# A change to a kernel

A Trainium2 kernel in Tile. Each change is traced through the code before it is run; then its result is given, and at the end why.

## The inputs

From the reference program:

~~~python
D_MODEL = 1024
BATCH = 1
SEQ = 1024
DEPTH = 1
CTX_LEN = 256
GRID_W = 64
RET_HEADS = 4
RET_DK = 128
RET_DV = 128
RET_QK = RET_HEADS * RET_DK
RET_V = RET_HEADS * RET_DV
DIFF_HEADS = 4
DIFF_HD = 64
DIFF_DV = 2 * DIFF_HD
DIFF_QK = DIFF_HEADS * 2 * DIFF_HD
DIFF_V = DIFF_HEADS * DIFF_DV
MIX_WIDTH = RET_V + DIFF_V
IN_COLS = 2 * RET_QK + 2 * RET_V + 2 * DIFF_QK + DIFF_V
D_FF = 2816
CONV_WIDTH = 3
CHUNK = 128
Q_BLOCK = 128
ROPE_BASE = 10000.0
EPS = 1e-6
GN_EPS = 1e-5
N_MOD = 6
kernel_name = "hybrid_retention_diffattn_dit_layer"
_drawn_inputs = setup_inputs
def setup_inputs(seed: int = 0) -> dict:
    key = jax.random.key(seed)
    ks = jax.random.split(key, 20)
    f32 = jnp.float32
    D = D_MODEL
    a = 5.0 + jnp.arange(RET_HEADS, dtype=f32)
    base_logit = jnp.log(2.0 ** a - 1.0)
    return {
        "x": jax.random.normal(ks[0], (BATCH, SEQ, D), f32),
        "c": jax.random.normal(ks[1], (BATCH, D), f32),
        "ctx": jax.random.normal(ks[2], (BATCH, CTX_LEN, D), f32),
        "c_ctx": jax.random.normal(ks[3], (D,), f32),
        "w_mod": jax.random.normal(ks[4], (DEPTH, D, N_MOD * D), f32) * (0.5 * D ** -0.5),
        "b_mod": jax.random.normal(ks[5], (DEPTH, N_MOD * D), f32) * 0.02,
        "norm1_g": 1.0 + 0.02 * jax.random.normal(ks[6], (DEPTH, D), f32),
        "w_in": jax.random.normal(ks[7], (DEPTH, D, IN_COLS), f32) * D ** -0.5,
        "ret_decay_logit": base_logit[None, None, :] + 0.1 * jax.random.normal(ks[8], (DEPTH, 2, RET_HEADS), f32),
        "ret_gn_g": 1.0 + 0.02 * jax.random.normal(ks[9], (DEPTH, 2, RET_V), f32),
        "diff_lambda": 0.1 * jax.random.normal(ks[10], (DEPTH, 4, DIFF_HD), f32),
        "diff_subln_g": 1.0 + 0.02 * jax.random.normal(ks[11], (DEPTH, DIFF_V), f32),
        "w_out": jax.random.normal(ks[12], (DEPTH, MIX_WIDTH, D), f32) * MIX_WIDTH ** -0.5,
        "norm2_g": 1.0 + 0.02 * jax.random.normal(ks[13], (DEPTH, D), f32),
        "w_up": jax.random.normal(ks[14], (DEPTH, D, 2 * D_FF), f32) * D ** -0.5,
        "conv_w": jax.random.normal(ks[15], (DEPTH, CONV_WIDTH, 2 * D_FF), f32) * CONV_WIDTH ** -0.5,
        "conv_b": 0.02 * jax.random.normal(ks[16], (DEPTH, 2 * D_FF), f32),
        "w_down": jax.random.normal(ks[17], (DEPTH, D_FF, D), f32) * D_FF ** -0.5,
        "final_g": 1.0 + 0.02 * jax.random.normal(ks[18], (D,), f32),
    }
def setup_inputs(seed=0):
    import zlib
    import numpy as np
    out = dict(_drawn_inputs(seed))
    spreads = {}
    factors = {'norm1_g': 6.214,
     'ret_gn_g': 8.0,
     'diff_lambda': 5.072,
     'diff_subln_g': 8.0,
     'norm2_g': 8.0,
     'conv_b': 8.0,
     'final_g': 2.903}
    for name, (base, spread) in spreads.items():
        noise = np.random.default_rng([zlib.crc32(name.encode()), seed]).standard_normal(out[name].shape)
        drawn = base * np.exp(spread * noise) if base else spread * noise
        out[name] = __import__('jax').numpy.asarray(drawn.astype(out[name].dtype))
    for name, factor in factors.items():
        out[name] = (out[name] * factor).astype(out[name].dtype)
    return out
~~~

## The kernel

This version passes the check below. Parts that the changes do not touch are left out, as marked.

~~~python
import itertools
from contextlib import ExitStack, nullcontext
import concourse.bass as bass
import concourse.tile as tile
from concourse import mybir
from concourse._compat import with_exitstack
F32 = mybir.dt.float32
F32R = mybir.dt.float32r
BF16 = mybir.dt.bfloat16
AF = mybir.ActivationFunctionType
ALU = mybir.AluOpType
AX = mybir.AxisListType
PSUM = bass.MemoryType.PSUM
DRAM = bass.MemoryType.DRAM
P = 128
D = 1024
KD = D // P
L = 1024
NT = L // P
# ... lines 20 to 23 left out
H = 4
# ... lines 25 to 42 left out
K_Q = K_REL + 2 * H * P
K_M = K_Q + 2 * H * P
K_K = K_M + 2 * P
NCONST = K_K + 2 * H
# ... lines 47 to 54 left out
OPS = dict(S="scores", M="least", E="exp", R="ratio", C="combine", T="turn", K="turned", V="values", O="out", Q="square", f="rstd", n="norm", Y="final", h="high", l="low")
# ... lines 56 to 58 left out
def r32(ap):
    return ap.bitcast(F32)
# ... lines 61 to 77 left out
):
    nc = tc.nc
    mm = nc.tensor.matmul
    kp = ctx.enter_context(tc.tile_pool(name="kp", bufs=1))
    edge = ctx.enter_context(tc.tile_pool(name="edge", bufs=1, side="right"))
    dr = ctx.enter_context(tc.tile_pool(name="dr", bufs=1, space=DRAM))
# ... lines 84 to 90 left out
    mhalf = kp.tile([P, 32], F32, name="mhalf")
    nc.vector.memset(mhalf, -0.5)
    ones = kp.tile([P, P], F32, name="ones")
    nc.vector.memset(ones, 1.0)
    def rsqrt(out_ap, in_ap, mul, eps, n):
        nc.vector.tensor_scalar(out=out_ap, in0=in_ap, scalar1=mul, scalar2=eps, op0=ALU.mult, op1=ALU.add)
        nc.gpsimd.tensor_tensor(out=out_ap, in0=out_ap, in1=mhalf[:, :n], op=ALU.pow)
    def order_only(ins, before):
        tc.add_manual_dep(ins, before.name, mybir.DependencyInfo(mybir.DependencyClass.NoSync, mybir.DependencyReason.DATA), reason="order")
    def in_order(start, engines=FORCE):
        last = {}
        for ins in nc.cur_bb.bb.instructions[start:]:
            if ins.engine not in engines:
                continue
            if ins.engine in last:
                order_only(ins, last[ins.engine])
            last[ins.engine] = ins
    def passes(ps, lt, rt, first, last, more=False):
        lh, ll = lt
        rh, rl = rt
# ... lines 111 to 113 left out
    rk_d = [dr.tile([P, L], F32, name=f"rk{h}") for h in range(H)]
    kvg_d = [dr.tile([P, H, 3, 2, P], F32, name=f"kvg{g}") for g in range(NKT // 2)]
    mod_d = [dr.tile([8, P, P], F32, name=f"mod{i}") for i in range(4)]
    part_d = [dr.tile([16, 32, 32], F32, name=f"part{i}") for i in range(4)]
    row_d = [dr.tile([32, 32], F32, name=f"row{i}") for i in range(4)]
    dq_d = [dr.tile([64, 2, 2, L], F32, name=f"dq{h}") for h in range(H)]
    dk_d = [dr.tile([64, 2, 2, LK], F32, name=f"dk{h}") for h in range(H)]
    dv_d = dr.tile([LK, 512], F32, name="dvd")
    x1_d = [dr.tile([P, D], F32, name=f"x1d{t}") for t in range(NT)]
# ... lines 123 to 131 stand in the diff
    nlam = kp.tile([P, 1], F32, name="nlam")
    subg = kp.tile([P, 2, H], F32, name="subg")
    aload = ctx.enter_context(ExitStack())
    with ExitStack() as p1:
        pctx = p1.enter_context(ExitStack())
        first = ExitStack()
        xr = first.enter_context(tc.tile_pool(name="xr", bufs=1, side="right"))
        hp = p1.enter_context(tc.tile_pool(name="hp", bufs=1))
        psx = p1.enter_context(ExitStack())
        pst = psx.enter_context(tc.tile_pool(name="pst1", bufs=3, space=PSUM, side="right"))
# ... lines 142 to 145 left out
        banks = dict(mm=itertools.cycle([ps_b] * 3 + [ps_a] * 2))
# ... lines 147 to 150 left out
        ev = p1.enter_context(tc.tile_pool(name="ev", bufs=2))
        wp = p1.enter_context(tc.tile_pool(name="wp", bufs=5))
        hT = [[hp.tile([P, KD, 512], F32R, name=f"hT{a}{i}") for i in range(2)] for a in range(2)]
        xs0 = [xr.tile([P, D], F32, name=f"xs{t}") for t in range(4)]
# ... lines 155 to 159 left out
        def split_slice(src, pool, spare=False):
            raw = ev.tile([P, 2, 512], F32, name="raw", tag="xhl") if spare else wr.tile([P, 2, 512], F32, name="raw")
            newest_raw[:] = newest_raw[-1:] + [nc.sync.dma_start(out=raw, in_=src)]
            if spare:
                order_only(newest_raw[1].ins, newest_raw[0].ins)
            whi = pool.tile([P, 2, 512], F32R, name="whi")
            wlo = pool.tile([P, 2, 512], F32R, name="wlo")
            high_parts.append(nc.scalar.copy(whi, raw))
            low_parts.append(nc.vector.tensor_tensor(out=wlo, in0=raw, in1=r32(whi), op=ALU.subtract))
            return whi, wlo
        last_low = []
        def stream_parts(b):
            sl = []
            def more():
                kk = len(sl)
                sl.append(split_slice(w_in[b][:, 2 * kk : 2 * kk + 2, :], m2p if (b, kk) in ((5, 1), (2, 3)) else wp, (b, kk) == (4, 3)))
                if (b, kk) == (1, 3):
                    last_low.append(low_parts[-1])
            def get(k, c0, c1):
                return tuple(t[:, k % 2, c0:c1] for t in sl[k // 2])
            return get, more
        def stream_block(b):
            get, more = stream_parts(b)
            for _ in range(KD // 2):
                more()
            return get
        rp = p1.enter_context(tc.tile_pool(name="rp", bufs=1))
        late = p1.enter_context(ExitStack())
        wr = late.enter_context(tc.tile_pool(name="wr", bufs=2))
# ... lines 189 to 197 left out
        def load_kv(h, g, nm, s0):
            kv = rt.tile([P, 2, 2, P], F32, name=nm, bufs=4)
# ... lines 200 to 203 left out
        def dv_row(c):
            return dv_d[c * P : (c + 1) * P, :].rearrange("p (h e) -> p h e", h=H)
        class Pair:
            def __init__(self, n):
                self.h, self.g = divmod(n, NT // 2)
                self.k = rt.tile([P, 2, P], F32, name="rk")
# ... lines 210 to 212 left out
            def score(self):
# ... lines 214 to 216 left out
                self.qq = rt.tile(over, F32, name="qq")
                nc.gpsimd.tensor_tensor(out=self.qq, in0=q.unsqueeze(2).to_broadcast(over), in1=qd[:, self.h].unsqueeze(1).to_broadcast(over), op=ALU.mult)
# ... lines 219 to 221 left out
                self.sc = rt.tile(over, F32, name="sc")
                nc.vector.tensor_tensor(out=self.sc, in0=pc.unsqueeze(2).to_broadcast(over), in1=dec[:, self.h].unsqueeze(1).to_broadcast(over), op=ALU.mult)
            def output(self, s):
                if s == 0:
                    self.po = tr_tile([P, 2, 2, P], "po")
                for d in range(2):
                    mm(self.po[:, s, d, :], self.sc[:, s, d, :], self.v[:, s, :], start=True, stop=False)
                    mm(self.po[:, s, d, :], self.qq[:, s, d, :], states_at[self.h][d][:, 2 * self.g + s, :], start=False, stop=True)
            def squares(self):
                self.o = rt.tile([P, 2, 2, P], F32, name="o")
                nc.scalar.copy(self.o, self.po)
                jk = rt.tile([P, P], BF16, name="jk")
                self.ss = rt.tile([P, 4], F32, name="ss")
# ... lines 235 to 241 stand in the diff
                    nc.vector.scalar_tensor_tensor(out=o, in0=o, scalar=self.ss[:, i : i + 1], in1=gn[:, i % 2, self.h * P : (self.h + 1) * P], op0=ALU.mult, op1=ALU.mult)
                self.y = rt.tile([P, 2, P], F32, name="y")
                nc.gpsimd.tensor_tensor(out=self.y, in0=self.o[:, :, 0, :], in1=self.o[:, :, 1, :], op=ALU.add)
                last_y[:] = [nc.gpsimd.tensor_tensor(out=self.y, in0=self.y, in1=self.sg, op=ALU.mult)]
            def turn(self, behind=None):
                pt = tr_tile([P, 2, P], "pyt")
                for s in range(2):
                    ins = nc.tensor.transpose(pt[:, s, :], self.y[:, s, :], ident)
# ... lines 250 to 264 stand in the diff
            one = [(0, 0, (0, 1)), (1, 0, (1, 0))]
            for g in range(1, 5):
                one += [(0, g, (0, 1) if g < 4 else (0,)), (1, 5 - g, (1, 0) if g < 4 else (1,))]
            seq = [(h, *step) for h in heads for step in one]
            kvs = []
            def load_until(n):
                for i in range(len(kvs), min(n, len(seq))):
                    h, d, g, _ = seq[i]
                    kvs.append(kvs[-1] if g == 0 and d == 1 else load_kv(h, g, "kvs", 0))
            def scaled_keys(i):
                h, d = seq[i][:2]
                ks = rt.tile([P, 2, P], F32, name="ks")
                keyed.append(nc.scalar.activation(ks, kvs[i][:, 0], AF.Copy, scale=kd[:, h, d : d + 1]))
                return ks
            load_until(4)
            yield
            ahead = scaled_keys(0)
            for i, (h, d, g, cs) in enumerate(seq):
                if i % len(one) == 0:
                    states_at[h] = [rt.tile([P, NT, P], F32, name=f"S{e}") for e in range(2)]
# ... lines 285 to 289 left out
                pu = tr_tile([P, 2, P], "pu")
                for c in cs:
                    mm(pu[:, c, :], ks[:, c, :], kv[:, 1, c, :], start=True, stop=True)
                for c in cs:
                    made[d] += 1
                    k = made[d] if made[d] >= 0 else NT - 1
                    dst = states_at[h][d][:, NT - 1 - k if d else k, :]
                    if last[d] is None:
                        nc.vector.tensor_copy(dst, pu[:, c, :])
                    else:
# ... lines 300 to 310 stand in the diff
            pairs, more = {}, states((2, 3))
            for n in range(-2, n_pairs + 3):
                if n + 2 < n_pairs:
                    pairs[n + 2] = Pair(n + 2)
                if n == -2:
                    continue
                if n + 1 < n_pairs:
                    pairs[n + 1].score()
                forming = per_head <= n < 3 * per_head
                if n == per_head - 1 or forming and n % 2 == 0:
                    next(more)
                yield
                if 0 <= n < n_pairs:
                    pairs[n].output(0)
                yield
                if forming:
                    next(more)
                yield
                if n == n_pairs + 2:
                    for _ in range(4):
                        yield
                    pairs[n - 3].turn(newest[0])
                elif n >= 3:
                    pairs[n - 3].turn()
# ... lines 335 to 341 stand in the diff
                    weight_sum(last_y[0])
                if forming:
                    next(more)
                yield
                yield
        side = {"g": iter(()), "rate": 0.0, "due": 0.0}
        def tick():
            side["due"] += side["rate"]
            while side["due"] >= 1.0:
                side["due"] -= 1.0
# ... lines 352 to 357 left out
        def natural(wget, lhs, tiles, finish):
            for t in tiles:
                pt = mm_tile("pn")
                for k in range(KD):
                    ins = passes(pt, lhs(t, k), wget(k, 0, 512), k == 0, k == KD - 1)
                    tick()
                stops.append(ins)
                finish(t, pt)
        def store_to(dst, func=AF.Copy, scale=1.0, c0=0, center=False):
            def fin(t, pt):
                st = ev.tile([P, 4, P], F32, name="st")
                nc.scalar.activation(st.rearrange("p h e -> p (h e)"), pt, func, scale=scale)
                if center:
# ... lines 371 to 373 left out
                    nc.vector.tensor_tensor(out=st, in0=st, in1=mu.unsqueeze(2).to_broadcast([P, 4, P]), op=ALU.subtract)
                nc.sync.dma_start(out=dst(c0 + t), in_=st)
            return fin
        def split_store(src, dst, eng=nc.vector):
            n = src.shape[-1]
            hl = ev.tile([P, 2, 512], F32R, name="xhl")
            nc.scalar.copy(hl[:, 0, :n], src)
            eng.tensor_tensor(out=hl[:, 1, :n], in0=src, in1=r32(hl[:, 0, :n]), op=ALU.subtract)
            nc.sync.dma_start(out=dst.rearrange("p m a l -> (p m) a l"), in_=r32(hl[:, :, :n]))
        def rotated(pt, dst, rtab, blk, scale, col0, h, hf, eng=nc.vector):
            if dst is None and hf == 0:
# ... lines 385 to 387 left out
            if dst is None:
                turned_q[h, hf] = xa
            xb = ev.tile([P, 512], F32, name="xb")
            halves = [nc.scalar.activation(xb[q : q + 64, :], pt[64 - q : P - q, :], AF.Copy, scale=scale) for q in (0, 64)]
            cs, sn = rtab[hf][:, 0, :], rtab[hf][:, 1, :]
            newest_read[:] = [nc.vector.scalar_tensor_tensor(out=xa, in0=pt, scalar=scale, in1=cs, op0=ALU.mult, op1=ALU.mult)]
            turned_by = eng.tensor_tensor(out=xb, in0=xb, in1=sn, op=ALU.mult)
            if eng is nc.gpsimd:
                first_turned.append(turned_by)
            both = nc.vector.tensor_tensor(out=xa, in0=xa, in1=xb, op=ALU.add)
            rotations.append((halves, newest_read[0], both))
# ... lines 399 to 401 left out
            elif dst is not None:
                nc.sync.dma_start(out=dst[h][:, c0 : c0 + 512], in_=xa)
            return xa
        def natural_copy(xa, h, hf):
# ... lines 406 to 409 left out
            key_copies.append(nc.scalar.copy(st, pk))
            for i in range(2):
                nc.sync.dma_start(out=kvg_d[1 + 2 * hf + i][:, h, 0], in_=st[:, 2 * i : 2 * i + 2, :])
        def transposed(wget, dst, rtab, blk, scale, col0, order, nat=False, eng=nc.vector):
            todo = None
            for h, hf in order:
                pt = mm_tile("pl")
                for k in range(KD):
                    newest[:] = [passes(pt, wget(k, h * P, (h + 1) * P), tuple(hT[a][hf][:, k, :] for a in range(2)), k == 0, k == KD - 1)]
# ... lines 419 to 421 left out
                xa = rotated(pt, dst, rtab, blk, scale, col0, h, hf, eng)
# ... lines 423 to 425 left out
        def modulations2():
            def load(n):
                wt = m2p.tile([P, D], F32, name="wm2", bufs=4)
# ... lines 429 to 432 left out
            for n in range(4 * KD + 3):
                if n < 4 * KD:
                    wts.append(load(n))
                i, k = divmod(n - 3, KD)
                if k == 0 and n >= 3:
                    done, acc = acc, m2p.tile([P, D], F32, name="macc", bufs=2)
                    nc.gpsimd.memset(acc, 0.0)
                    tc.keep_in_program_order(nc.sync.dma_start(out=acc[0:1, :], in_=rows[:, R_BMOD + (2 + i) * D : R_BMOD + (3 + i) * D]))
                if n >= 3:
                    added = nc.vector.scalar_tensor_tensor(out=acc, in0=wts.pop(0), scalar=csil[:, k, 0:1], in1=acc, op0=ALU.mult, op1=ALU.add)
                    if i == 3 and k > 3:
                        late_adds.append(added)
                if k == 3 and i > 0:
                    nc.gpsimd.dma_start(out=mod_d[i - 1].rearrange("r (q b) c -> (r q) (b c)", b=KD), in_=done)
                yield
            yield
            yield
            last_mod.append(nc.gpsimd.dma_start(out=mod_d[3].rearrange("r (q b) c -> (r q) (b c)", b=KD), in_=acc))
        last_mod = []
        def column_sums(i):
            t1 = ev.tile([P, 2, 512], F32, name="t1", tag="xhl").rearrange("p a b -> p (a b)")
            load = nc.gpsimd.dma_start(out=t1.rearrange("p (r c) -> p r c", c=P), in_=mod_d[i].rearrange("r p c -> p r c"))
            order_only(load.ins, last_mod[0].ins)
# ... lines 456 to 465 left out
        by_head = [(h, hf) for h in range(H) for hf in range(2)]
        m2c = p1.enter_context(ExitStack())
        with ExitStack() as p0:
            xp = p0.enter_context(tc.tile_pool(name="xp", bufs=1))
# ... lines 470 to 481 left out
            def mod_row(d):
                rws[d] = xp.tile([P, 2 * P], F32, name="rw", bufs=2)
                nc.scalar.copy(rws[d], mods[:, d % 2])
# ... lines 485 to 491 left out
            def square(xt, col):
                sq = xp.tile([P, D], BF16, name="sq", bufs=1)
                nc.scalar.activation(sq, xt, AF.Square, accum_out=sm[:, col : col + 1])
            def power(col):
                rsqrt(sm[:, col : col + 1], sm[:, col : col + 1], 1.0 / D, EPS, 1)
            def scale(xt, col, c0=0, c1=D):
                nc.vector.tensor_scalar(out=xt[:, c0:c1], in0=xt[:, c0:c1], scalar1=sm[:, col : col + 1], scalar2=None, op0=ALU.mult)
            def modulate(tiles, d, who, hi, lo, late=False):
                n = len(tiles) * P
                pt = pst.tile([P, 512], F32, name="pt", tag="tr")
                for i, t in enumerate(tiles):
                    nc.tensor.transpose(pt[:, i * P : (i + 1) * P], t[:, d * P : (d + 1) * P], ident)
                sh = mcol[:, d, 0, who : who + 1]
                a = mcol[:, d, 1, who : who + 1]
                nc.scalar.activation(hi, pt[:, :n], AF.Identity, scale=a, bias=sh)
                tmp = xp.tile([P, 512], F32, name="tmp", bufs=2)
                if late and d == 4:
                    nc.scalar.activation(tmp[:, :n], pt[:, :n], AF.Identity, scale=a, bias=sh)
                else:
                    nc.vector.tensor_scalar(out=tmp[:, :n], in0=pt[:, :n], scalar1=a, scalar2=sh, op0=ALU.mult, op1=ALU.add)
                eng = nc.gpsimd if d % 2 and d > 1 and (d, late) != (KD - 1, True) else nc.vector
                eng.tensor_tensor(out=lo, in0=tmp[:, :n], in1=r32(hi), op=ALU.subtract)
            mods, wts, rws = mm_tile("pr").rearrange("p (a b) -> p a b", a=2), {}, {}
            part = [mm_tile("pn") for _ in range(4)]
            sl, raws, xc = [], [], []
            xs1 = [xp.tile([P, D], F32, name=f"xs1_{t}") for t in range(4)]
            def wget(k, c0, c1):
                return tuple(t[:, k % 2, c0:c1] for t in sl[k // 2])
            def w_load(kk, i0=0, i1=2, eng=nc.sync):
                if i0 == 0:
                    raws.append(wr.tile([P, 2, 512], F32, name="raw"))
                eng.dma_start(out=raws[-1][:, i0:i1], in_=w_in[6][:, 2 * kk + i0 : 2 * kk + i1, :])
            def w_split(i0=0, i1=2, only=None):
                if i0 == 0 and only is not nc.vector:
                    sl.append(tuple(wp.tile([P, 2, 512], F32R, name=nm) for nm in ("whi", "wlo")))
                hi, lo = (t[:, i0:i1] for t in sl[-1])
                raw = raws[len(sl) - 1][:, i0:i1]
                if only is not nc.vector:
                    nc.scalar.copy(hi, raw)
                if only is not nc.scalar:
# ... lines 532 to 601 left out
            for k in range(KD):
# ... lines 603 to 659 left out
                if k == 5:
# ... lines 661 to 663 left out
                    for t in range(NTC):
                        xc.append(xp.tile([P, D], F32, name="xc", tag="wt", bufs=5))
# ... lines 666 to 688 left out
            for t in (4, 5):
                pt = mm_tile("pn")
# ... lines 691 to 710 left out
        for ins, before in zip(w_copies, (-4, -3, -2, -1)):
# ... lines 712 to 715 left out
        for h in range(H):
            pt = mm_tile("pc")
# ... lines 718 to 721 left out
        with tc.tile_pool(name="rc0", bufs=1) as r0:
# ... lines 723 to 772 left out
        for added in late_adds:
# ... lines 774 to 779 left out
        rt = rtx.enter_context(tc.tile_pool(name="rt", bufs=2, side="right", reuse_waits="tile"))
# ... lines 781 to 784 left out
        order_only(rotations[-2][1].ins, low_parts[slice0].ins)
# ... lines 786 to 790 left out
        banks.update(mm=itertools.cycle([ps_a, ps_a, mm2]), tr=itertools.cycle([pst] * 3 + [tr2] * 2))
        copied_at = []
        def copied_states():
            copied_at.append(len(nc.cur_bb.bb.instructions))
            natural_copy(*last_rk)
            copied_at[:] = [nc.cur_bb.bb.instructions[copied_at[0]]]
            yield from states((0, 1))
# ... lines 798 to 800 left out
        order_only(copied_at[0], stops[first_stop].ins)
        for made_key in keyed[:2]:
            order_only(made_key.ins, rk_turned.ins)
# ... lines 804 to 813 left out
        banks["mm"] = itertools.repeat(ps_a)
# ... lines 815 to 817 left out
        n_units = NT * H
        units = {}
        class Unit:
            def __init__(self, i):
# ... lines 822 to 825 left out
                self.pa, self.p, self.pt, self.aT = {}, {}, {}, None
# ... lines 827 to 843 left out
            def turn(self, g):
                self.pt[g] = psa.tile([P, 4, P], F32, name="pt", tag="s", bufs=2)
                for i in range(min(4, NKT - 4 * g)):
                    nc.tensor.transpose(self.pt[g][:, i, :], self.p[0][:, (4 * g + i) * P : (4 * g + i + 1) * P], ident)
            def turned(self, g):
                if self.aT is None:
                    self.aT = at.tile([P, NKT, P], F32, name="aT")
                n = min(4, NKT - 4 * g)
                nc.scalar.copy(self.aT[:, 4 * g : 4 * g + n, :], self.pt[g][:, :n, :])
# ... lines 853 to 857 left out
            def out(self):
                self.o = at.tile([P, P], F32, name="oa")
                nc.scalar.copy(self.o, self.pv)
            def square(self):
                self.ss = at.tile([P, 1], F32, name="ssa")
                jk = at.tile([P, P], BF16, name="jka")
                nc.scalar.activation(jk, self.o, AF.Square, accum_out=self.ss)
                self.e = at.tile([P, 1], F32, name="e")
                nc.gpsimd.tensor_tensor(out=self.e, in0=self.s[:, 0:1], in1=self.s[:, 0:1], op=ALU.mult)
            def rstd(self):
                nc.vector.scalar_tensor_tensor(out=self.ss, in0=self.e, scalar=EPS * P, in1=self.ss, op0=ALU.mult, op1=ALU.add)
                self.pool_ins = nc.gpsimd.tensor_tensor(out=self.ss, in0=self.ss, in1=mhalf[:, :1], op=ALU.pow)
            def norm(self):
                nc.scalar.activation(self.o, self.o, AF.Copy, scale=self.ss)
            def final(self):
                self.hi, self.lo = (yT[a][self.qt // 4][:, H + self.h, self.qt % 4 * P : (self.qt % 4 + 1) * P] for a in range(2))
# ... lines 874 to 877 left out
            def low(self):
                nc.vector.scalar_tensor_tensor(out=self.lo, in0=self.py, scalar=self.gain, in1=r32(self.hi), op0=ALU.mult, op1=ALU.subtract)
# ... lines 880 to 883 left out
        def load(i):
# ... lines 885 to 894 left out
            if i == 0:
                parts = []
                for m in (1, 0):
                    parts += [q_part(a, m, m + 1, 0, 2 * P) for a in range(2)]
                    parts += [k_part(a, m, m + 1) for a in range(2)]
                parts += [q_part(a, 0, 2, 2 * P, 4 * P) for a in range(2)]
                for before, part in zip(parts, parts[1:]):
                    order_only(part.ins, before.ins)
# ... lines 903 to 917 left out
        for i in range(3):
            with tc.issue_after(last_y[0].ins):
                fore.append(load(i))
        def early():
            for u in range(3):
                units[u] = Unit(u)
                vars(units[u]).update(fore[u])
            for n in range(max(AHEAD) + 1):
                for op in AHEAD.get(n, "").split():
                    u = int(op[0]) if op[0].isdigit() else 0
                    at = len(nc.cur_bb.bb.instructions)
                    units[u].run(op[1:] if u else op)
                    made[op] = nc.cur_bb.bb.instructions[at]
                yield
# ... lines 932 to 936 left out
        order_only(made["1C"], newest_read[0].ins)
        order_only(made["R"], made["M0"])
        order_only(made["C"], made["1M0"])
        halves, read, both = rotations[-2]
        for half in halves:
            order_only(half.ins, made["E1"])
        order_only(read.ins, made["M0"])
        order_only(both.ins, made["1M1"])
        with tc.issue_after(first_turned[0].ins):
            load_values(0)
        order_only(first_turned[1].ins, last_va[0].ins)
        for had in fore + [vars(units[u]) for u in range(3)]:
# ... lines 949 to 951 left out
    ypa = ctx_ya.enter_context(tc.tile_pool(name="ypa", bufs=1))
    ctx_y = ctx.enter_context(ExitStack())
    ypb = ctx_y.enter_context(tc.tile_pool(name="ypb", bufs=1))
    yT = [[p.tile([P, KD, 512], F32R, name=f"yT{a}{i}") for i, p in enumerate((ypa, ypb))] for a in range(2)]
    ctx_wo = ctx.enter_context(ExitStack())
    wo = ctx_wo.enter_context(tc.tile_pool(name="wo", bufs=1, reuse_waits="tile"))
    g1 = wo.tile([P, D], F32, name="g1")
    def out_weights(srcs, sl, eng=nc.sync, low=nc.vector, lag=0, after=()):
        raws = []
        srcs = [src[:, k, :] for src in srcs for k in range(4)]
        for k in range(len(srcs) + lag):
            if k < len(srcs):
                raw = wo.tile([P, 512], F32, name="woraw", bufs=5)
                wo_loads.append(eng.dma_start(out=raw, in_=srcs[k]))
                raws.append(raw)
            yield
            if k >= lag:
                whi = wo.tile([P, 512], F32R, name="wohi", bufs=8)
                wlo = wo.tile([P, 512], F32R, name="wolo", bufs=8)
                wo_casts.append(nc.scalar.copy(whi, raws[k - lag]))
                part = low.tensor_tensor(out=wlo, in0=raws[k - lag], in1=r32(whi), op=ALU.subtract)
                for ins in after:
                    order_only(part.ins, ins.ins)
# ... lines 975 to 987 stand in the diff
        turns = {}
        start = len(nc.cur_bb.bb.instructions)
        order = sorted(TAU.items(), key=lambda it: it[1] % 1.0)
        for n in range(n_units + 8):
            if 2 < n < n_units:
                units[n] = Unit(n)
                vars(units[n]).update(fore[n])
# ... lines 995 to 1012 stand in the diff
                u = n - int(t)
                if 0 <= u < n_units and (u > 1 or op not in EARLY) and (op, u) not in MOVED:
                    turns[op, u] = len(nc.cur_bb.bb.instructions)
                    units[u].run(op)
                    turns[op, u] = nc.cur_bb.bb.instructions[turns[op, u]]
                for o, v in MOVED.get((op, u), ()):
                    units[v].run(o)
                if op == "f" and n >= 12:
                    with tc.issue_after(units[min(n - 6, n_units - 1)].pool_ins.ins):
                        next(wo_gen, None)
            if n + 3 < n_units:
                after = units[n - 5].pool_ins if n >= 5 else last_va[0]
                with tc.issue_after(after.ins):
                    fore.append(load(n + 3))
# ... lines 1027 to 1034 left out
    def split_op(src, after=None):
        hi = wop.tile([P, 4, P], F32R, name="whi")
        lo = wop.tile([P, 4, P], F32R, name="wlo")
        cast = nc.scalar.copy(hi, src)
        highs.append(cast)
        if after is not None:
            order_only(cast.ins, after.ins)
        lows.append(nc.vector.tensor_tensor(out=lo, in0=src, in1=r32(hi), op=ALU.subtract))
        return hi, lo
    def raw_load(name, src, o=None):
        o = wst.tile([P, KD, P], F32, name=name) if o is None else o
        nc.sync.dma_start(out=o, in_=src)
        return o
    steps = []
    def product(ps, op, tt, first):
        hi, lo = op
        for k in range(4):
            steps.append(passes(ps, (hi[:, k, :], lo[:, k, :]), (tt[0][:, k, :], tt[1][:, k, :]), first and k == 0, k == 3, not first))
            tick()
    B11, B21, B22, T1 = [tuple(yT[a][i][:, c : c + 4, :] for a in range(2)) for i, c in ((0, 0), (0, 4), (1, 0), (1, 4))]
    keptp = ctx.enter_context(ExitStack())
    x1k = keptp.enter_context(tc.tile_pool(name="x1k", bufs=1, side="right", reuse_waits="tile"))
# ... lines 1057 to 1062 left out
    x1 = [(x1lp if t < 4 else x1hp).tile([P, D], F32, name=f"x1_{t}") for t in range(NT - 1)]
    x1.append(x1k.tile([P, D], F32, name="x1_7"))
# ... lines 1065 to 1067 left out
    for t in range(NT):
        x1_loads.append(nc.sync.dma_start(out=x1[t], in_=x[t * P : (t + 1) * P, :]))
    def norm2(t):
        sq = xo.tile([P, D], BF16, name="sq2")
        nc.scalar.activation(sq, x1[t], AF.Square, accum_out=sm2[:, t : t + 1])
        rsqrt(sm2[:, t : t + 1], sm2[:, t : t + 1], 1.0 / D, EPS, 1)
# ... lines 1074 to 1078 left out
    def turned(hf, d, raw, on_act):
        pt = pst.tile([P, 512], F32, name="pt3", tag="bank")
        for i in range(4):
            last_turn[hf, d] = nc.tensor.transpose(pt[:, i * P : (i + 1) * P], x1[4 * hf + i][:, d * P : (d + 1) * P], ident)
        if on_act:
            nc.scalar.activation(raw, pt, AF.Identity, scale=m2[:, 1, d : d + 1], bias=m2[:, 0, d : d + 1])
        else:
            nc.vector.tensor_scalar(out=raw, in0=pt, scalar1=m2[:, 1, d : d + 1], scalar2=m2[:, 0, d : d + 1], op0=ALU.mult, op1=ALU.add)
    def split_to(src, tt, c):
        nc.scalar.copy(tt[0][:, c, :], src)
        nc.vector.tensor_tensor(out=tt[1][:, c, :], in0=src, in1=r32(tt[0][:, c, :]), op=ALU.subtract)
    def turned0():
        for d in range(KD):
            turned(0, d, raw0[:, d, :], d % 2 == 0)
            split_to(raw0[:, d, :], (B11, B21)[d // 4], d % 4)
            yield
# ... lines 1095 to 1098 left out
    def plain(o, src):
        nc.sync.dma_start(out=o, in_=src)
    def added(o, src):
        nc.gpsimd.dma_start(out=o, in_=src, accum_op=ALU.add)
    def up_sums(j):
# ... lines 1104 to 1108 left out
        added(s2, b1)
        added(s2, b2)
        added(s1, b2)
        added(s3, b1)
# ... lines 1113 to 1116 left out
    def up_rest(j, ops):
# ... lines 1118 to 1124 left out
        added(b[:, 0:4, :], ops["p6"])
# ... lines 1126 to 1128 left out
            ops.update(p1=a[:, 0:4, :], p2=a[:, 4:8, :])
    def sums_in_place(a, b):
        a1, a2, b1, b2 = a[:, 0:4, :], a[:, 4:8, :], b[:, 0:4, :], b[:, 4:8, :]
        nc.gpsimd.tensor_tensor(out=b1, in0=b1, in1=b2, op=ALU.add)
        nc.gpsimd.tensor_tensor(out=a1, in0=b1, in1=a1, op=ALU.add)
        nc.gpsimd.tensor_tensor(out=a2, in0=a2, in1=a1, op=ALU.add)
    plus_one = nc.vector.tensor_scalar(out=m2[:, 1, :], in0=m2[:, 1, :], scalar1=1.0, scalar2=None, op0=ALU.add)
    for i in range(3):
        gate_cols = cl[:, COL_CW + i * 44 + NF : COL_CW + (i + 1) * 44]
        nc.vector.tensor_scalar(out=gate_cols, in0=gate_cols, scalar1=-1.0, scalar2=None, op0=ALU.mult)
# ... lines 1139 to 1145 stand in the diff
    def out_step(cc, a, sl, first, last, by_tile=False):
        order = [(k, t) for t in range(4) for k in range(4)] if by_tile else [(k, t) for k in range(4) for t in range(4)]
        for k, t in order:
            ins = passes(cc[t], tuple(g[:, k, t * P : (t + 1) * P] for g in a), sl[k], first and k == 0, last and k == 3, not first)
            groups.append(ins)
            if len(groups) in (1, 8):
                order_only(turns[("T1", n_units - 2) if len(groups) == 1 else ("Y", n_units - 1)], ins.ins)
            tick()
            if by_tile and k == 3:
                yield t
    def run(g):
        for _ in g:
            pass
    def weights(src, *after):
# ... lines 1160 to 1173 stand in the diff
            part = nc.vector.scalar_tensor_tensor(out=tt[1][:, k, :], in0=raw[:, k, :], scalar=sign, in1=r32(tt[0][:, k, :]), op0=ALU.mult, op1=ALU.subtract)
            for ins in after:
                order_only(part.ins, ins.ins)
            parts.append(part)
        return parts
    def gate(dst, src, part, op, eng=nc.vector):
        gated = wo.tile([P, 512], F32, name="gated", bufs=2)
        nc.vector.tensor_tensor(out=gated, in0=src, in1=g1[:, part], op=ALU.mult)
        return eng.tensor_tensor(out=dst[:, part], in0=dst[:, part], in1=gated, op=op)
    def done(t, part):
        nc.sync.dma_start(out=x1_d[t][:, part], in_=x1[t][:, part])
    run(wo_gen)
    c1 = [(psB if t < 2 else psC).tile([P, 512], F32, name=f"o1_{t}", tag="bank") for t in range(4)]
    c2 = [psA.tile([P, 512], F32, name=f"o2_{t}", tag="bank") for t in range(4)]
    run(out_step(c1, Y12, wo_first[:4], True, True, True))
    sum_operand(t1_d, Y11, 0)
    w3 = weights(ws_d[3])
# ... lines 1191 to 1197 stand in the diff
    for t in range(4):
# ... lines 1199 to 1214 stand in the diff
    run(out_step(c1, Y12, w6, False, True))
    for t in range(4):
# ... lines 1217 to 1223 stand in the diff
    for t in out_step(c1, Y11, w7, False, True, True):
        gate(rows0[t], c1[t], right, ALU.subtract)
        done(t, right)
        norm2(t)
    w2 = weights(A12)
    beside(turned0(), 0.36, -3.0)
    for t in out_step(c1, Y12, w4, False, True, True):
        gate(rows1[t], c1[t], right, ALU.subtract, nc.gpsimd)
        done(4 + t, right)
    c1 = [(psB if t < 2 else psC).tile([P, 512], F32, name=f"o3_{t}", tag="bank") for t in range(4)]
    for t in out_step(c1, Y22, w2, True, True, True):
        gate(rows1[t], c1[t], left, ALU.subtract)
        done(4 + t, left)
# ... lines 1237 to 1247 left out
    def turned1():
        def less(o, a, b):
            nc.vector.tensor_tensor(out=o, in0=a, in1=b, op=ALU.subtract)
        def negated_less(o, a, b):
            nc.vector.scalar_tensor_tensor(out=o, in0=a, scalar=-1.0, in1=b, op0=ALU.mult, op1=ALU.subtract)
        for c in range(4):
# ... lines 1254 to 1257 left out
            yield
# ... lines 1259 to 1265 left out
            yield
        for c in range(4):
# ... lines 1268 to 1271 left out
            yield
    def bank(name, pool=None):
        return (next(bank_cycle) if pool is None else pool).tile([P, 512], F32, name=name, tag="bank")
    def first_sum(chain, second, after=None):
        ua = cmb.tile([P, L], F32, name="ua", bufs=2)
        copy = nc.scalar.copy(ua[:, :512], chain)
        if after is not None:
            order_only(copy.ins, after.ins)
        nc.vector.tensor_tensor(out=ua[:, :512], in0=second, in1=ua[:, :512], op=ALU.add)
        return ua
    def in_place(j):
        a, b = raws[j]
        return dict(p3=a[:, 4:8, :], p4=b[:, 4:8, :], p5=b[:, 0:4, :], p6=a[:, 0:4, :], p7=b[:, 0:4, :])
    chain, second, first, fifth, third = {}, {}, {}, {}, {}
# ... lines 1286 to 1288 left out
    for j in range(NPRE):
        chain[j] = bank("chain", psA)
        product(chain[j], early[j][0], B11, True)
        second[j] = bank("second", psB)
        product(second[j], early[j][1], B21, True)
        if j == 0:
            order_only(last_turn[1, 0].ins, steps[-2].ins)
            order_only(last_turn[1, 4].ins, steps[-1].ins)
        if j < 2:
            split_ahead += [split_op(ops[i][("p5", "p3")[j]]) for i in range(NSUM)]
            if j == 0:
                for i in range(NSUM):
                    plain(ops[i]["p7"], w_up[i][:, 0:4, :])
                    added(ops[i]["p7"], w_up[i + NF][:, 0:4, :])
            first[j] = first_sum(chain[j], second[j])
    ops.append(up_sums(NSUM))
# ... lines 1305 to 1314 left out
    bank_cycle = itertools.cycle([psC] * 2 + [psB] * 2 + [psA] * 4)
    with ExitStack() as p4:
        up = p4.enter_context(tc.tile_pool(name="up", bufs=2, side="right", reuse_waits="tile"))
        def conv(u, idx, after=None):
# ... lines 1319 to 1321 left out
            if after is not None:
                order_only(ins.ins, after.ins)
# ... lines 1324 to 1327 left out
        def down_operands(j, g):
# ... lines 1329 to 1332 left out
            if not odd:
                s34 = up.tile([P, 2, 512], F32, name="s34", bufs=1)
                nc.vector.tensor_tensor(out=s34[:, 0, :], in0=lo, in1=hi, op=ALU.subtract)
# ... lines 1336 to 1340 left out
            nc.vector.tensor_tensor(out=s21[:, 0, :], in0=s21[:, 1, :], in1=held["lo"], op=ALU.subtract)
            eng.dma_start(out=a_d[1][m], in_=s21)
            nc.vector.tensor_tensor(out=held["s34"][:, 1, :], in0=lo, in1=s21[:, 0, :], op=ALU.subtract)
            eng.dma_start(out=a_d[2][m], in_=held["s34"])
        class Block:
# ... lines 1346 to 1352 left out
            def begin(self):
                j = self.j
                if j < NPRE:
                    self.chain = chain[j]
                else:
                    self.chain, second[j] = bank("chain"), bank("second")
                    product(self.chain, self.op("p1"), B11, True)
                    product(second[j], self.op("p2"), B21, True)
                self.ua = first[j] if j in first else first_sum(self.chain, second[j], last.copied if j == NSUM else None)
                self.ub = up.tile([P, L], F32, name="ub")
            def middle(self):
                j = self.j
                product(self.chain, self.op("p6"), T2, False)
                if j == 1:
                    order_only(last.ended[2].ins, steps[-1].ins)
                self.copied = nc.scalar.copy(self.ua[:, 512:], self.chain)
# ... lines 1369 to 1374 left out
                product(self.chain, self.op("p7"), T3, False)
                copied.append(nc.scalar.copy(self.ub[:, 512:], self.chain))
                nc.vector.tensor_tensor(out=self.ub[:, 512:], in0=self.fifth, in1=self.ub[:, 512:], op=ALU.add)
            def end(self):
                if self.j >= NSUM:
                    product(self.third, self.op("p3"), B22, False)
                product(self.chain, self.op("p4"), T4, False)
                self.ended = steps[-4:]
                nc.vector.tensor_tensor(out=self.ua[:, 512:], in0=self.third, in1=self.ua[:, 512:], op=ALU.add)
                nc.scalar.copy(self.ub[:, :512], self.chain)
            def gated(self, after=None):
                ta = conv(self.ua, self.j, copied[1] if self.j == 1 else None)
                tb = conv(self.ub, self.j + NF, after if self.j == 0 else None)
                silu = nc.scalar.activation(ta, ta, AF.Silu)
                silus[self.j] = silu
                if after is not None:
                    order_only(silu.ins, after.ins)
# ... lines 1392 to 1394 left out
        for j in range(NF):
            late_gate = 0 < j < 4
            if NSUM < j + 1 < NF:
                ops.append(up_sums(j + 1))
            blk = Block(j)
            blk.begin()
            if last is not None:
# ... lines 1402 to 1409 left out
        for ins in (silus[0], turned_on[NF]):
            order_only(ins.ins, high_of[NSUM, "p6"].ins)
        order_only(taps[1].ins, low_of[NPRE, "p2"].ins)
        order_only(mults[1].ins, low_of[NSUM, "p4"].ins)
        C = 512
# ... lines 1415 to 1437 left out
    with ExitStack() as p5:
# ... lines 1439 to 1442 left out
        def a_pair(i, m, n=2, alone=False):
            if n == 1:
                raw = resident(F32)
                nc.sync.dma_start(out=raw, in_=a_d[i][m][:, 0, :])
            else:
                raw = flat(raw_load(next(slots), a_d[i][m].rearrange("p c (a b) -> p (c a) b", b=P)))
# ... lines 1449 to 1497 left out
        def gated_row(t, cols, src, xt, tmp=None):
# ... lines 1499 to 1603 left out
        for n in range(2):
            part = slice(n * C // 2, (n + 1) * C // 2)
# ... lines 1606 to 1643 left out
def lay_out(inputs):
# ... lines 1645 to 1660 left out
    pairs = w_in[4:6].reshape(2, P, KD, H, 2, 64).swapaxes(4, 5)
# ... lines 1662 to 1688 left out
~~~

## The check

Each version is built for the chip and then run in the instruction-level simulator with its race detector on. The run must end, and the outputs must be finite and agree with the reference within bounds. A version can fail by a data race, a semaphore race, a deadlock, NaN or inf, wrong values, a read of memory that it has not written, or a refusal by the build. The simulator fills memory that was never written with NaN and refuses most reads of bytes that still belong to an earlier tile. Tile gives a tile its slot at its first write; tiles of one tag take their slots in the order in which the code first writes them, while other ready work may be reordered; a deadlock over slots is found when the kernel is built.

## Change 1, to the kernel above

~~~diff
--- before.py
+++ after.py
@@ -123,9 +123,9 @@
     M = NF // 2
     a_d = [[dr.tile([P, 2, 512], F32, name=f"ad{i}_{m}") for m in range(M)] for i in range(3)]
     a_d.append([dr.tile([P, 2, 512], F32, name=f"ad3_{m}") for m in range((M + 1) // 2)])
-    yr_d = dr.tile([P, 2, H, 512], F32, name="yrd")
+    yr_d = dr.tile([P, H, 512], F32, name="yrd")
     sg_d = [dr.tile([P, H, 512], F32, name=f"sgd{i}") for i in range(4)]
-    v12_d, b22_d, t1_d, t4_d = sg_d
+    t1_d, t2_d, t3_d, t4_d = sg_d
     ws_d = [dr.tile([P, 4, 512], F32, name=f"wsd{i}") for i in range(4)]
     A11, A12, A21, A22 = [w_out[i][:, c : c + 4, :] for i in range(2) for c in (0, 4)]
     m2 = kp.tile([P, 2, KD], F32, name="m2")
@@ -235,7 +235,7 @@
                 for i in range(4):
                     nc.scalar.activation(jk, self.o[:, i // 2, i % 2, :], AF.Square, accum_out=self.ss[:, i : i + 1])
                 nc.scalar.activation(self.ss, self.ss, AF.Identity, bias=geps)
-                self.power = nc.gpsimd.tensor_tensor(out=self.ss, in0=self.ss, in1=mhalf[:, :4], op=ALU.pow)
+                nc.gpsimd.tensor_tensor(out=self.ss, in0=self.ss, in1=mhalf[:, :4], op=ALU.pow)
             def gate(self):
                 for i in range(4):
                     o = self.o[:, i // 2, i % 2, :]
@@ -250,15 +250,13 @@
                     if behind is not None:
                         order_only(ins.ins, behind.ins)
                 left = H * NT // 2 - 1 - (self.h * NT // 2 + self.g)
-                yr = rt.tile([P, 2, 2, P], F32R, name="yr", bufs=1) if left > 1 else rt.tile([P, 2, 2, P], F32R, name="yr", tag=("qq", "sc")[left])
-                o = self.g % 2 * 2 * P
-                if self.g // 2 == 0:
-                    nc.scalar.mul(r32(yr[:, 0]), pt, -1.0)
-                    nc.sync.dma_start(out=v12_d[:, self.h, o : o + 2 * P].rearrange("p (s l) -> p s l", s=2), in_=r32(yr[:, 0]))
-                    return
-                nc.scalar.copy(yr[:, 0], pt)
-                nc.vector.tensor_tensor(out=yr[:, 1], in0=pt, in1=r32(yr[:, 0]), op=ALU.subtract)
-                nc.sync.dma_start(out=yr_d[:, :, self.h, o : o + 2 * P].rearrange("p a (s l) -> p a s l", s=2), in_=r32(yr))
+                yr = rt.tile([P, 2, P], F32, name="yr") if left > 1 else rt.tile([P, 2, 2, P], F32, name="yr", tag=("qq", "sc")[left])[:, 0]
+                second, o = self.g // 2, self.g % 2 * 2 * P
+                nc.scalar.mul(yr, pt, 1.0 if second else -1.0)
+                for to in (yr_d,) if second else (t3_d, t1_d):
+                    nc.sync.dma_start(out=to[:, self.h, o : o + 2 * P].rearrange("p (s l) -> p s l", s=2), in_=yr)
+                if second:
+                    nc.gpsimd.dma_start(out=t1_d[:, self.h, o : o + 2 * P].rearrange("p (s l) -> p s l", s=2), in_=yr, accum_op=ALU.add)
         keyed, key_copies = [], []
         states_at, last_y, turned_q, newest, first_turned, newest_read, rotations, made = {}, [], {}, [], [], [], [], {}
         def states(heads):
@@ -300,11 +298,11 @@
                         nc.vector.scalar_tensor_tensor(out=dst, in0=last[d], scalar=cd[:, d * H + h : d * H + h + 1], in1=pu[:, c, :], op0=ALU.mult, op1=ALU.add)
                     last[d] = dst
                 yield
-        w_terms = [(i, a, k) for i, a in ((0, A22), (2, A21), (1, ws_d[0]), (3, ws_d[1])) for k in range(4)]
+        w_terms = [(i, a, k) for i, a in ((0, A22), (2, A21), (1, ws_d[0]), (3, ws_d[1])) for k in (0, 2)]
         def weight_sum(after):
             if w_terms:
                 i, a, k = w_terms.pop(0)
-                added = nc.gpsimd.dma_start(out=ws_d[i][:, k, :], in_=a[:, k, :], accum_op=ALU.add)
+                added = nc.gpsimd.dma_start(out=ws_d[i][:, k : k + 2, :], in_=a[:, k : k + 2, :], accum_op=ALU.add)
                 order_only(added.ins, after.ins)
         def outputs():
             n_pairs, per_head = H * NT // 2, NT // 2
@@ -335,7 +333,6 @@
                 if 0 <= n < n_pairs:
                     pairs[n].output(1)
                     pairs[n].squares()
-                    weight_sum(pairs[n].power)
                 yield
                 if 0 <= n - 1 < n_pairs:
                     pairs[n - 1].gate()
@@ -975,13 +972,22 @@
                 sl.append((whi, wlo))
     wo_first, wo_casts, wo_loads = [], [], []
     wo_gen = out_weights((A11, ws_d[0]), wo_first, nc.gpsimd, nc.gpsimd, 2)
+    def first_tokens():
+        raws = []
+        for h in range(H + 2):
+            if h < H:
+                raws.append(wo.tile([P, 512], F32, name="woraw", bufs=5))
+                nc.gpsimd.dma_start(out=raws[h], in_=yr_d[:, h, :])
+            yield
+            if h > 1:
+                nc.scalar.copy(yT[0][1][:, h - 2, :], raws[h - 2])
+                nc.gpsimd.tensor_tensor(out=yT[1][1][:, h - 2, :], in0=raws[h - 2], in1=r32(yT[0][1][:, h - 2, :]), op=ALU.subtract)
+    wo_gen = itertools.chain(first_tokens(), wo_gen)
     def joined_tokens(h, half):
         raw = wo.tile([P, 512], F32, name="woraw", bufs=5)
         nc.gpsimd.tensor_tensor(out=raw, in0=r32(yT[0][half][:, H + h, :]), in1=r32(yT[1][half][:, H + h, :]), op=ALU.add)
-        if half:
-            nc.gpsimd.dma_start(out=t4_d[:, h, :], in_=raw, accum_op=ALU.add)
-        else:
-            nc.sync.dma_start(out=b22_d[:, h, :], in_=raw)
+        for to in (t4_d,) if half else (t2_d, t3_d):
+            nc.gpsimd.dma_start(out=to[:, h, :], in_=raw, accum_op=ALU.add)
     with ExitStack() as p2:
         at = p2.enter_context(tc.tile_pool(name="at", bufs=2, reuse_waits="tile"))
         psa = p2.enter_context(tc.tile_pool(name="psa", bufs=1, space=PSUM, reuse_waits="tile"))
@@ -995,18 +1001,11 @@
             if n == 9:
                 with tc.issue_after(units[n - 5].pool_ins.ins):
                     nc.gpsimd.dma_start(out=g1, in_=row_d[0].rearrange("p c -> (p c)").partition_broadcast(P))
-            if n in (8, 10):
-                with tc.issue_after(units[n - 5].pool_ins.ins):
-                    nc.gpsimd.dma_start(out=yT[n // 2 - 4][1][:, 0:H, :], in_=yr_d[:, n // 2 - 4])
             if n == 4:
-                nc.sync.dma_start(out=t1_d[:, :, :], in_=yr_d[:, 0])
-            if n == 20:
-                nc.sync.dma_start(out=t4_d[:, :, :], in_=t1_d[:, :, :])
-            for src in {8: (yr_d[:, 1],), 14: (v12_d,)}.get(n, ()):
-                with tc.issue_after(units[n - 5].pool_ins.ins):
-                    for h in (0, 2):
-                        nc.gpsimd.dma_start(out=t1_d[:, h : h + 2, :], in_=src[:, h : h + 2, :], accum_op=ALU.add)
-            for half, when in ((0, (10, 17, 25, 33)), (1, (23, 28, 32))):
+                nc.sync.dma_start(out=t2_d[:, :, :], in_=t1_d[:, :, :])
+            if n in (17, 23, 28):
+                nc.sync.dma_start(out=t4_d[:, (17, 23, 28).index(n), :], in_=t2_d[:, (17, 23, 28).index(n), :])
+            for half, when in ((0, (12, 18, 25, 33)), (1, (21, 27, 31))):
                 if n in when:
                     joined_tokens(when.index(n), half)
             for op, t in order:
@@ -1139,7 +1138,6 @@
     order_only(plus_one.ins, turns["M0", n_units - 8])
     nc.vector.tensor_tensor(out=m2[:, 1, :], in0=m2[:, 1, :], in1=cl[:, COL_N2 : COL_N2 + KD], op=ALU.mult)
     rows0, rows1 = x1[:4], x1[4:]
-    v_added = []
     left, right = slice(0, 512), slice(512, D)
     (Y11, Y21), (Y12, Y22) = (B11, B21), (B22, T1)
     groups = []
@@ -1160,14 +1158,14 @@
         sl = []
         run(out_weights((src,), sl, after=after))
         return sl
-    def sum_operand(src, tt, half, plus=None, turn=False, after=()):
+    def sum_operand(src, tt, half, turn=False, after=()):
         raw = raw0[:, 4 * half : 4 * half + 4, :]
-        nc.sync.dma_start(out=raw, in_=src[:, :, :])
-        if plus is not None:
-            for h in (0, 2):
-                added = nc.gpsimd.dma_start(out=raw[:, h : h + 2, :], in_=plus[:, h : h + 2, :], accum_op=ALU.add)
-                order_only(added.ins, units[n_units - 1].pool_ins.ins)
-                v_added.append(added)
+        n = H if src is not t4_d else H - 1
+        nc.sync.dma_start(out=raw[:, :n, :], in_=src[:, :n, :])
+        if n < H:
+            nc.sync.dma_start(out=raw[:, 3, :], in_=t2_d[:, 3, :])
+            for a in range(2):
+                nc.gpsimd.tensor_tensor(out=raw[:, 3, :], in0=raw[:, 3, :], in1=r32(yT[a][1][:, D // P - 1, :]), op=ALU.add)
         sign, parts = -1.0 if turn else 1.0, []
         for k in range(H):
             cast = nc.scalar.mul(tt[0][:, k, :], raw[:, k, :], sign)
@@ -1191,7 +1189,7 @@
     last_cast = wo_casts[-1]
     for t in range(4):
         order_only(x1_loads[t].ins, wo_loads[-1].ins)
-    sum_operand(t1_d, Y12, 1, b22_d, True, (last_cast,))
+    sum_operand(t2_d, Y12, 1, True, (last_cast,))
     run(out_step(c2, Y11, wo_first[4:], True, True))
     for t in range(4):
         gate(rows1[t], c1[t], left, ALU.add)
@@ -1199,16 +1197,13 @@
         freed = gate(rows0[t], c2[t], right, ALU.subtract)
     w6 = weights(ws_d[1], freed)
     run(out_step(c2, Y21, w3, False, True))
-    parts = sum_operand(v12_d, Y11, 0, b22_d, after=(wo_casts[-1], freed))
+    parts = sum_operand(t3_d, Y11, 0, after=(wo_casts[-1], freed))
     pre = [raw_load("wra" if j < 2 else "wrb", w_up[j]) for j in range(NPRE)]
     early = [[split_op(a[:, c : c + 4, :]) for c in (0, 4)] for a in pre]
     for part in lows[-2 * NPRE :]:
         order_only(part.ins, freed.ins)
     for part in parts:
         order_only(part.ins, lows[-1].ins)
-    for a in range(2):
-        part = nc.gpsimd.dma_start(out=t4_d[:, H - 1, :], in_=r32(yT[a][1][:, D // P - 1, :]), accum_op=ALU.add)
-        order_only(part.ins, v_added[-1].ins)
     w7 = weights(ws_d[2])
     for t in range(4):
         gate(rows0[t], c2[t], left, ALU.add)
@@ -1217,7 +1212,7 @@
         freed = gate(rows0[t], c1[t], left, ALU.add)
         done(t, left)
     w4 = weights(A22, freed)
-    sum_operand(t4_d, Y12, 1, b22_d, after=(freed,))
+    sum_operand(t4_d, Y12, 1, after=(freed,))
     raws = [up_load(j) for j in range(NSUM)]
     for a, b in raws:
         sums_in_place(a, b)
~~~

### Trace

**Step 1. The hunks.**
- a. `yr_d` becomes `[P, H, 512]`; `sg_d[0..3]` are renamed `t1_d, t2_d, t3_d, t4_d`.
- b. `self.power` and its `weight_sum` call go.
- c. `turn`: `yr` is F32 `[P, 2, P]` (tag `yr`, or `qq`/`sc`). It is stored to `t3_d`, `t1_d` or `yr_d`, with a new accumulating DMA into `t1_d`.
- d. `w_terms`: 8 terms of two `k` slices each.
- e. `first_tokens` loads `yr_d` through tag `woraw` and splits it into `yT[a][1][:, 0:4]`; it is chained ahead of `wo_gen`.
- f. `joined_tokens` accumulates into `t2_d`, `t3_d` or `t4_d`.
- g. Unit loop: new copies `t1_d`→`t2_d`→`t4_d` and new `when` lists.
- h. `sum_operand` loses `plus` and forms head 3 of `t4_d` in `raw0`; `v_added` goes; three callers change.

**Step 2. `turn`, by hand.** Call R1, R2 the retention outputs of the two token halves and A1, A2 the attention outputs.
- g=0: second=0, o=0, −R1 is written plainly to `t3_d` and `t1_d`, columns 0:256. g=1 does the same for 256:512.
- g=2: second=1, o=0, +R2 goes to `yr_d` and is added into `t1_d[:, h, 0:256]`. g=3 covers 256:512.

Can the add meet unwritten bytes? Turns come in pair order, n = 4h+g, so pair 4h+2 adds onto what pair 4h wrote. The Trainium skill, "DMA: Bandwidth & Descriptors", states that queues do not order DMAs, that the earlier DMA's completion must be awaited, and that accumulation is issued from GpSimd. The add is `nc.gpsimd.dma_start`, and `t1_d` is a `dr.tile`, so Tile sees both accesses and places the wait. Result: `t1_d` = R2−R1, `t3_d` = −R1, `yr_d` = R2.

**Step 3. `yr` slots and operands.** Two slots of 1024 bytes replace one of 2048. Pairs 14 and 15 (left=1, 0) take `sc` and `qq` slots of 2048 bytes, whose holders were last read by `output(1)` at n≤15, before the turns at n=17 and 18. `nc.scalar.mul(yr, pt, …)` reads PSUM on ScalarE. Both DMAs read SBUF, F32 to F32, so the sync queue needs no cast. The removed VectorE subtraction takes away only its own waits on `pt` and `yr`.

**Step 4. Weight sums.** The remaining call, `weight_sum(last_y[0])` after `gate()`, runs for n−1 = 0..15: 16 calls for 8 terms. Pop order is (0,k0), (0,k2), (2,k0), (2,k2), (1,k0), (1,k2), (3,k0), (3,k2), so `ws_d[0]` is complete before it feeds `ws_d[1]`, and `ws_d[1]` before `ws_d[3]`. Slices 0:2 and 2:4 cover all four `k`. No printed line still names `self.power` or `pairs[n].power`.

**Step 5. Copy and add order in the unit loop.** At n=4, `t2_d` = `t1_d`.

| head | A1 into `t2_d`, `t3_d` | copy to `t4_d` | A2 into `t4_d` |
|---|---|---|---|
| 0 | 12 | 17 | 21 |
| 1 | 18 | 23 | 27 |
| 2 | 25 | 28 | 31 |
| 3 | 33 | none | none |

Every row rises left to right, so no copy misses an add or overwrites one. The loop ends at n=39, past 33. `t4_d[:, 3]` is never written; step 8 tests who reads it.

**Step 6. Are the half-1 reads too early?** They move from 23, 28, 32 to 21, 27, 31. The map from unit to (h, qt) and `TAU` are left out. The printed constants bound the timing. The half-0 list of `when` advances 6 to 8 per head, with NT=8, and head 3, half 0 is read at n=33. That fits head-major order, where units 24..27 have run `low` before n=33. Head 2, half 1 is then units 20..23, finished before n=29, against the read at 31. Head 1 finishes before 21 against 27, and head 0 before 13 against 21. The smallest margin is two trips. The half-0 reads move later (12, 18) or stay.

**Step 7. `first_tokens` and tag `woraw` (5 slots).** `next(wo_gen)` runs once per n from 12.
- n=12: joined tile J12, then r0. n=13: r1. n=14: r2.
- n=15: split r0 into head 0, load r3. The five slots are J12, r0..r3.
- n=16, 17: split r1, r2.
- n=18: J18, split r3, weight load w0. n=19, 20: w1, w2.
- n=21: J21 with at most J18, w0, w1, w2 alive, then w0 is split and w3 loads.
- n=25: J25 beside w4..w6, then w7. n=28: w7 is split.

Is a sixth slot ever wanted from a reader written later? No more than three weight raws await a split when a new tile is taken, and each J tile is read by DMAs written at once. J12's DMAs wait on the add that fills their tile, the n=4 copy and the retention stores, all written earlier. No cycle forms.

`h > 1` gives heads 0..3 for h=2..5, all written before `out_step(c1, Y12, wo_first[:4], …)`, and `run(wo_gen)` drains the chain. The GpSimd subtraction has SBUF operands only and reads the high part through `r32`. The `issue_after` edges point back to `units[n - 6].pool_ins`, an earlier instruction.

**Step 8. `sum_operand` values, old against new.**
- First call: `t1_d` = R2−R1 in both.
- Second: old −(`t1_d`+`b22_d`); new −`t2_d` = −(R2−R1+A1). `True` lands on `turn` and `(last_cast,)` on `after` in the new signature.
- Third: old −R1+A1; new `t3_d` = −R1+A1.
- Fourth: old (R2−R1+A2)+A1; new heads 0..2 from `t4_d` = `t2_d`+A2.

For `t4_d`, n=3, so `src[:, :n, :]` skips the unwritten head. `raw[:, 3, :]` comes from `t2_d[:, 3, :]` plus `yT[0][1][:, 7]` and `yT[1][1][:, 7]`. Are those still A2 of head 3? They lie in `Y22` = `yT[a][1][:, 4:8]`. The `sum_operand` calls write only `Y11` and `Y12` (slices 0:4), and `Y22` is consumed later by `out_step(c1, Y22, w2, …)`. The four sums agree with the old ones up to fp32 rounding order.

**Step 9. The two in-place GpSimd adds.** The second reads what the first wrote, and the ScalarE cast reads both. The Trainium skill, "GPSIMD Engine Reference", warns that consecutive Pool instructions are no barrier across cores. Each core here stays on its own partitions, and Tile tracks the read-after-write on `raw0`. The removed `order_only` edges were NoSync edges on removed DMAs, so no data wait leaves with them. `v12_d`, `b22_d` and `v_added` vanish from every printed line.

**Step 10. Weighing.** No fault follows from the printed lines: values match, slots suffice, SBUF use is unchanged and the engines are legal. The riskiest new access is the read-modify-write chain `t2_d`→`t4_d`. It is closed by the order of `n in (17, 23, 28)` between the two `when` lists and by `n = H if src is not t4_d else H - 1`. The earlier half-1 reads of step 6 come next. The forecast is that this version passes.

Verdict before the run: it passes the check (chance of passing: 88 in 100).

### Result

The version passed the check.

## Why change 1 passed

A near version produced NaN or inf:

~~~text
NonfiniteError: sgd3_155 has 65536 nan elements, 25%
~~~

From that version to this one:

~~~diff
--- before.py
+++ after.py
@@ -1004,7 +1004,7 @@
             if n == 4:
                 nc.sync.dma_start(out=t2_d[:, :, :], in_=t1_d[:, :, :])
-            if n in (17, 23, 30):
-                nc.sync.dma_start(out=t4_d[:, n // 6 - 2, :], in_=t2_d[:, n // 6 - 2, :])
-            for half, when in ((0, (12, 18, 25, 33)), (1, (21, 28, 34))):
+            if n in (17, 23, 28):
+                nc.sync.dma_start(out=t4_d[:, (17, 23, 28).index(n), :], in_=t2_d[:, (17, 23, 28).index(n), :])
+            for half, when in ((0, (12, 18, 25, 33)), (1, (21, 27, 31))):
                 if n in when:
                     joined_tokens(when.index(n), half)
@@ -1161,6 +1161,7 @@
     def sum_operand(src, tt, half, turn=False, after=()):
         raw = raw0[:, 4 * half : 4 * half + 4, :]
-        nc.sync.dma_start(out=raw, in_=src[:, :, :])
-        if src is t4_d:
+        n = H if src is not t4_d else H - 1
+        nc.sync.dma_start(out=raw[:, :n, :], in_=src[:, :n, :])
+        if n < H:
             nc.sync.dma_start(out=raw[:, 3, :], in_=t2_d[:, 3, :])
             for a in range(2):
~~~

The weakest place is `t4_d`, the tile `sgd3`. It gets its first bytes only from the per-head copies out of `t2_d`, and `joined_tokens` then adds onto them with `accum_op=ALU.add`. The rule comes from the code and the check: every head must be written plainly before it is accumulated into or read, since unwritten memory holds NaN.

Two lines keep this. `(17, 23, 28).index(n)` gives heads 0, 1, 2, each after its `t2_d` add (12, 18, 25) and before its `t4_d` add (21, 27, 31). `n = H if src is not t4_d else H - 1` keeps the load off head 3, which is never written.

The near version used `n // 6 - 2` with n in (17, 23, 30), giving heads 0, 1, 3. Head 2 was never copied, and the add at n=34 landed on NaN. One head is 128 × 512 = 65536 of 262144 elements, the 25% of the message. The message names no instruction; the reader is likely the whole load `src[:, :, :]`. On a chip that sum would rest on stale DRAM (not run).

With the index mended alone, the whole load would read unwritten head 3 (not run). The simulator pass settles nothing about the chip.

The trace in hindsight. Steps 5 and 8 decided it: the table puts copies of heads 0..2 between their two adds, and the load is shown to skip head 3.

Step 6 rested on a guess, head-major unit order, with `TAU` and the unit map left out; the pass settles for the simulator that the reads at 21, 27, 31 find finished values. Step 3 took the 2048-byte `qq` and `sc` slots without the printed shape `over`. Step 4 rested on the left-out first writes of `ws_d`. The build confirms step 7: no slot cycle on `woraw`.

To carry over. When a DRAM tile is filled slice by slice and then accumulated into, evaluate the index expression for every trip and confirm that each slice gets its plain write before its add. Check also that later loads cover only slices that were written.
